# A change to a kernel

A Trainium2 kernel in raw Bass. Each change is traced through the code before it is run; then its result is given, and at the end why.

## The inputs

From the reference program:

~~~python
D_MODEL = 1024
BATCH = 1
SEQ = 1024
DEPTH = 2
DEC_BATCH = 8
DEC_SEQ = 1
PAST_LEN = 2048
PAGE_SIZE = 128
N_EVEN = (DEPTH + 1) // 2
N_ODD = DEPTH // 2
HA = 4
DA = D_MODEL // (4 * HA)
DVA = 2 * DA
HB = 4
DKB = D_MODEL // (2 * HB)
DVB = D_MODEL // (2 * HB)
C_QKV_B = 2 * HB * DKB + HB * DVB
GDN_CONV = 4
GDN_CHUNK = 64
D_CONV = D_MODEL
CONV_W = 31
D_FF = -(-8 * D_MODEL // (3 * 256)) * 256
NUM_BUCKETS = 32
MAX_DISTANCE = 128
QBLOCK = 128
RMS_EPS = 1e-6
LN_EPS = 1e-5
IN_SIZES = (HA * 2 * DA, HA * 2 * DA, HA * DVA, C_QKV_B, HB * DVB, HB, HB)
IN_COLS = sum(IN_SIZES)
IN_SPLITS = tuple(int(s) for s in np.cumsum(IN_SIZES)[:-1])
MIX_OUT = HA * DVA + HB * DVB
kernel_name = 'hybrid_diffattn_gdn_conformer_step'
~~~

The reference program's inputs, by name, type and shape:

~~~text
x_prompt: float32 [1, 1024, 1024]
x_sample: float32 [8, 1, 1024]
cache_attn_k: float32 [1, 160, 128, 4, 128]
cache_attn_v: float32 [1, 160, 128, 4, 128]
page_table: int32 [8, 16]
state_gdn_conv: float32 [1, 8, 3, 1536]
state_gdn_s: float32 [1, 8, 4, 128, 128]
state_conv_buf: float32 [1, 8, 30, 1024]
norm_mix: float32 [2, 1024]
norm_ffn: float32 [2, 1024]
norm_final: float32 [1024]
w_in: float32 [1, 1024, 3592]
w_out: float32 [1, 1024, 1024]
gdn_conv_w: float32 [1, 4, 1536]
gdn_A_log: float32 [1, 4]
gdn_dt_bias: float32 [1, 4]
gdn_norm_w: float32 [1, 128]
lam_q1: float32 [1, 64]
lam_k1: float32 [1, 64]
lam_q2: float32 [1, 64]
lam_k2: float32 [1, 64]
diff_subln_w: float32 [1, 128]
rel_bias: float32 [32, 4]
conv_w_pw1: float32 [1, 1024, 2048]
conv_b_pw1: float32 [1, 2048]
conv_w_dw: float32 [1, 31, 1024]
conv_b_dw: float32 [1, 1024]
conv_ln_g: float32 [1, 1024]
conv_ln_b: float32 [1, 1024]
conv_w_pw2: float32 [1, 1024, 1024]
conv_b_pw2: float32 [1, 1024]
ffn_w_gate: float32 [2, 1024, 2816]
ffn_w_up: float32 [2, 1024, 2816]
ffn_w_down: float32 [2, 2816, 1024]
~~~

## The kernel

This version passes the check below. Parts that the changes do not touch are left out, as marked.

~~~python
import math
from contextlib import ExitStack
import numpy as np
import concourse.bass as bass
from concourse import mybir
F32, I32, U8, F32R = mybir.dt.float32, mybir.dt.int32, mybir.dt.uint8, mybir.dt.float32r
ALU = mybir.AluOpType
ACT = mybir.ActivationFunctionType
AX = mybir.AxisListType
ds = bass.ds
P = 128
D = 1024
KD = D // P
T = 1024
NB = T // P
B = 8
TT = T + B
NCH = 3
CH = TT // NCH
H = 4
DA = 64
FF = 2816
KF = FF // P
SLAB = KF // 2
CW = 31
GW = 4
CQ = 1536
PAST = 2048
PG = 16
NBUCKET, MAXD = 32, 128
NEG = -1e30
LN_EPS = 1e-5
LAM0 = 0.8 - 0.6 * math.exp(-0.3 * 0)
LEVELS = 7
GL = T + CW - 1 + B
V_MIX0, V_MIX1, V_FFN0, V_FFN1, V_FIN, V_BA, V_BG, V_BDW, V_LG, V_LB, V_BPW2, V_WDW = range(12)
NV = V_WDW + CW
# ... lines 38 to 42 left out
def shape_constants():
    i = np.arange(P)
    ident = np.eye(P, dtype=np.float32)
    triu = (i[:, None] <= i[None, :]).astype(np.float32)
    causal = np.where(i[None, :] >= i[:, None], 0.0, NEG).astype(np.float32)
    merge = np.zeros((P, 2, LEVELS, P), np.int32)
# ... lines 49 to 53 left out
    hot = np.zeros((NBUCKET, 384), np.float32)
    for m in range(256):
        hot[bucket(255 - m), m] = 1
    hots = np.zeros((NBUCKET, 3, P), np.float32)
    for r in range(P):
        hots[bucket(P - r), 0, r] = 1
        hots[NBUCKET - 1, 1, r] = 1
        hots[0, 2, r] = 1
    halves = np.zeros((P, 2, P), np.float32)
    halves[:DA, 0] = 1
    halves[DA:, 1] = 1
    return dict(c_ident=ident, c_triu=triu, c_causal=causal, c_merge=merge.reshape(P, -1), c_hot=hot,
                c_hots=hots.reshape(NBUCKET, -1), c_halves=halves.reshape(P, -1))
class Chain:
    def __init__(self, eng, sem):
        self.eng, self.sem, self.n, self.i, self.per = eng, sem, 0, None, 0
    def __call__(self, ins):
        ins.then_inc(self.sem, 1)
        self.n += 1
        self.eng.wait_ge(self.sem, self.n if self.i is None else self.i * self.per + self.n)
    def lagged(self, ins):
        ins.then_inc(self.sem, 1)
        self.n += 1
        self.eng.wait_ge(self.sem, self.n - 1 if self.i is None else self.i * self.per + (self.n - 1))
    def settle(self):
        self.eng.wait_ge(self.sem, self.n if self.i is None else self.i * self.per + self.n)
    def enter(self, i, per_round):
        self.i, self.per, self.start = i, per_round, self.n
    def leave(self, rounds):
        assert self.n - self.start == self.per, (self.n - self.start, self.per)
        self.n = self.start + rounds * self.per
        self.i = None
class Marks:
    def __init__(self, sem, **steps):
        self.sem, self.steps = sem, steps
    def wait(self, eng, name, n=1):
        before = list(self.steps)[:list(self.steps).index(name)]
        eng.wait_ge(self.sem, sum(self.steps[x] for x in before) + n)
class Gemm:
    def __init__(self, sems, rounds, last=(2, 5, 8, 11)):
        self.full, self.free = sems["full"], sems["free"]
        self.last = last
        self.per, self.rounds = last[3] + 1, rounds
        self.jobs0 = sems["jobs"]
        sems["jobs"] += self.per * rounds
    def grant(self, eng, parities):
        if self.jobs0 == 0:
            for p in parities:
                eng.sem_inc(self.free[p], 3)
    def wait_bank(self, pe, i, j):
        pe.wait_ge(self.free[j % 2], i * (self.per // 2) + (self.jobs0 // 2 + j // 2 + 1))
    def wait_full(self, eng, i, j):
        eng.wait_ge(self.full, i * self.per + (self.jobs0 + j + 1))
    def wait_read(self, eng, i, j):
        self.wait_pair(eng, i, j, j % 2)
    def wait_pair(self, eng, i, j, parity):
        eng.wait_ge(self.free[parity], i * (self.per // 2) + (self.jobs0 // 2 + j // 2 + 4))
    def wait_all_read(self, eng):
        for p in (0, 1):
            eng.wait_ge(self.free[p], 3 + (self.jobs0 + self.rounds * self.per) // 2)
def build(nc, a, o):
    with ExitStack() as ctx:
        def sb(name, shape, dt=F32):
            return ctx.enter_context(nc.sbuf_tensor(name, shape, dt))
        def sem(name):
            return ctx.enter_context(nc.semaphore(name))
        bank = ctx.enter_context(nc.psum_tensor("bank", [P, 8, 512], F32))
        place = {"res_a": -(-nc.sbuf_base // 32) * 32}
        res_a = sb("res_a", [P, KD, TT])
        res_b = sb("res_b", [P, KD, TT])
        place["big"] = -(-nc.sbuf_base // 32) * 32
        big = sb("big", [P, KF * TT])
        place["wring"] = -(-nc.sbuf_base // 32) * 32
        wring = sb("wring", [P, 4, SLAB, P])
        def rounded(name, where, off, shape):
            return nc.alloc_sbuf_tensor_at(name, shape, F32R, offset=place[where] + 4 * off)
        tmp = sb("tmp", [P, 4, CH])
        rstd = sb("rstd", [P, NCH, CH])
        ident = sb("ident", [P, P])
        ones = sb("ones", [P, P])
        triu = sb("triu", [P, P])
        causal = sb("causal", [P, P])
        merge = sb("merge", [P, 2, LEVELS, P], U8)
        halves = sb("halves", [P, 2, P])
        vec = sb("vec", [P, KD, NV])
        gcw = sb("gcw", [P, 12, GW])
        gst = sb("gst", [P, 12, B, GW - 1])
        sbias = sb("sbias", [P, 3, H])
        gate0 = sb("gate0", [P, 2, H])
        hw = sb("hw", [P, 2])
        lam = sb("lam", [P, 8])
        pages = sb("pages", [1, P], I32)
        aw = sb("aw", [P, B, PG, H])
        gnew = sb("gnew", [P, 12, GW - 1 + B])
        wba = sb("wba", [P, KD, 2 * H])
        sq = sb("sq", [P, 12, B])
        probs = sb("probs", [P, B, PG, 2 * H])
        state = sb("state", [P, H, P])
        state_flat = state[:].rearrange("p h e -> p (h e)")
        small = sb("small", [P, 512])
        park = nc.dram_tensor("park", (P, KD * TT), F32, kind="Internal")
        brow = nc.dram_tensor("brow", (P, H, 384), F32, kind="Internal")
        decay_rows_out = nc.dram_tensor("decay_rows", (NB * H, P), F32, kind="Internal")
        def tiles(n0, n):
            return big[:, n0 * TT:(n0 + n) * TT].rearrange("p (n t) -> p n t", n=n)
        def flat(off, *shape, parts=P):
            n = int(np.prod(shape))
            v = big[0:parts, off:off + n]
            names = "abc"[:len(shape)]
            if len(shape) == 1:
                return v
            return v.rearrange(f"p ({' '.join(names)}) -> p {' '.join(names)}", **{k: s for k, s in zip(names[1:], shape[1:])})
# ... lines 166 to 181 stand in the diff
        ones_set = sem("ones_set")
        xt_full = sem("xt_full")
        xt_act = sem("xt_act")
        xt_dve = sem("xt_dve")
        set_mm = sem("set_mm")
        lam_prod = sem("lam_prod")
        set_dve = sem("set_dve")
        lam_exp = sem("lam_exp")
        bias_io = sem("bias_io")
        dve_step, pool_step = sem("dve_step"), sem("pool_step")
        w_in = [sem(f"w_in{s}") for s in range(4)]
        w_rounds = [0, 0]
        n_sq, n_acc = sem("n_sq"), sem("n_acc")
        n_mm = sem("n_mm")
        n_log = sem("n_log")
        n_rstd = sem("n_rstd")
        n_out = sem("n_out")
# ... lines 199 to 224 stand in the diff
            if q >= 2:
                pe.wait_ge(n_log, q - 1)
            for u in range(2):
                mm = pe.matmul(bank[:, 6 + q % 2, 0:CH], ones[:, :], tmp[:, u, :], start=(u == 0), stop=(u == 1))
            mm.then_inc(n_mm, 1)
        def norm_root(act, nn, c, eps=1e-6):
            q = 3 * nn + c
            act.wait_ge(n_mm, q + 1)
            act.activation(rstd[:, c, :], bank[:, 6 + q % 2, 0:CH], ACT.Ln, scale=1.0 / D, bias=eps).then_inc(n_log, 1)
            act.wait_ge(n_log, q + 1)
            act.activation(rstd[:, c, :], rstd[:, c, :], ACT.Exp, scale=-0.5).then_inc(n_rstd, 1)
        def norm_apply(dve, nn, c, x, out, wv):
            dve.wait_ge(n_rstd, 3 * nn + c + 1)
            for k in range(KD):
                dve.scalar_tensor_tensor(out[:, k, chunk(c)], x[:, k, chunk(c)], vcol(wv, k), rstd[:, c, :],
                                         ALU.mult, ALU.mult).then_inc(n_out, 1)
        def load_slab(sp, g, i, s, source, before):
            if not isinstance(i, int):
                g.wait_full(sp, i, g.last[s] - g.per)
            elif i:
                g.wait_full(sp, i - 1, g.last[s])
            elif before is not None:
                before.wait_full(sp, before.rounds - 1, before.last[s])
            w = source(i, s)
            sp.dma_start(wring[:, s, 0:w.shape[1], :], w).then_inc(w_in[s], 16)
        def stream(sp, g, source, before, room={}):
            for s in range(4):
                if s in room:
                    room[s]()
                load_slab(sp, g, 0, s, source, before)
            with sp.Fori(1, g.rounds) as i:
                for s in range(4):
                    load_slab(sp, g, i, s, source, before)
        def job(pe, g, i, j, slots, rhs):
            g.wait_bank(pe, i, j)
            total, k = sum(n for _, n in slots), 0
            for s, n in slots:
                for kk in range(n):
                    mm = pe.matmul(bank[:, j % 6, 0:CH], wring[:, s, kk, :], rhs(k, j), start=(k == 0), stop=(k == total - 1))
                    k += 1
            mm.then_inc(g.full, 1)
# ... lines 266 to 280 stand in the diff
        g_att = Gemm(g_sems, 3)
        w_in0 = a["w_in"].rearrange("e k n -> (e k) n")
# ... lines 283 to 301 stand in the diff
                    (pages[:], a["page_table"].rearrange("(o b) g -> o (b g)", o=1)),
                    (gate0[:, 0, :], a["gdn_A_log"].broadcast_to([P, H])), (gate0[:, 1, :], a["gdn_dt_bias"].broadcast_to([P, H])),
# ... lines 304 to 412 stand in the diff
        def pool_part1(pool, step):
# ... lines 414 to 419 stand in the diff
        skv_copied = sem("skv_copied")
        skv_out = sem("skv_out")
        ktok = flat(21600, 2, 512)
        vtok = res_a[:].rearrange("p k t -> p (k t)")[:, 4 * TT:4 * TT + NB * 512].rearrange("p (n e) -> p n e", n=NB)
        skv = flat(16480, 2, 512, parts=B)
        def kv_pe(pe):
            g_att.wait_all_read(pe)
            for n in range(NB):
                for kv in range(2):
                    if n >= 2:
                        pe.wait_ge((k_copied, v_copied)[kv], n - 1)
                    for h in range(H):
                        mm = pe.transpose(bank[:, 2 * (n % 2) + kv, h * P:(h + 1) * P], qkv[:, 4 + 4 * kv + h, n * P:(n + 1) * P], ident[:, :])
                    mm.then_inc(kv_full, 1)
            for kv in range(2):
                for h in range(H):
                    mm = pe.transpose(bank[0:B, 4 + kv, h * P:(h + 1) * P], qkv[:, 4 + 4 * kv + h, T:TT], ident[:, :])
            mm.then_inc(kv_full, 1)
        def kv_act(act):
            for n in range(NB):
                act.wait_ge(kv_full, 2 * n + 1)
                if n >= 2:
                    act.wait_ge(k_out[n % 2], 16 * (n // 2))
                act.activation(ktok[:, n % 2, :], bank[:, 2 * (n % 2), :], ACT.Copy).then_inc(k_copied, 1)
        def kv_dve(dve):
            for n in range(NB):
                dve.wait_ge(kv_full, 2 * n + 2)
                if n == 0:
                    dve.wait_ge(x_parked, 16)
                dve.tensor_copy(vtok[:, n, :], bank[:, 2 * (n % 2) + 1, :]).then_inc(v_copied, 1)
            dve.wait_ge(kv_full, 2 * NB + 1)
            dve.tensor_copy(skv[:, 0, :], bank[0:B, 4, :])
            dve.tensor_copy(skv[:, 1, :], bank[0:B, 5, :]).then_inc(skv_copied, 1)
            dve.tensor_copy(sq[:], qkv[:, :, T:TT]).then_inc(skv_copied, 1)
        def kv_sp(sp):
            kp = o["new_k_prompt"].rearrange("e o (n p) h d -> (e o n) p (h d)", p=P)
            vp = o["new_v_prompt"].rearrange("e o (n p) h d -> (e o n) p (h d)", p=P)
# ... lines 457 to 464 left out
        mix = res_a
        PROB2 = 2 * SLAB * P
        prob = [flat(12384, 2, T), flat(12384 + 2 * T, 2, T),
                wring[:].rearrange("p s k n -> p (s k n)")[:, PROB2:PROB2 + 2 * T].rearrange("p (m t) -> p m t", m=2)]
        wT = flat(16480, 2, NB, P)
        biasT = flat(18528, H, 256)
        qs, ks = flat(19552, T), flat(20576, T)
        osb = flat(21600, NB, P)
        osq = tmp[:].rearrange("p s c -> p (s c)")[:, 0:NB * P].rearrange("p (n e) -> p n e", n=NB)
# ... lines 474 to 487 left out
        def att_pool(pool):
            pool.wait_ge(n_out, 1)
            pool.dma_start(biasT, bass.AP(tensor=brow, offset=P - 1, ap=[[H * 384 - 1, P], [384, H], [1, 256]])).then_inc(bias_io, 16)
            g_att.wait_all_read(pool)
            with pool.Fori(0, H) as h:
                pool.wait_ge(z_late, 16 * h + 2)
                pool.wait_ge(z_early, 12 * h + 2)
                pool.tensor_copy(qs, big[:, ds(h * TT, T)])
                pool.tensor_copy(far, sbias[:, 1, ds(h, 1)])
                pool.tensor_copy(ks, big[:, ds((h + 4) * TT, T)]).then_inc(head_in, 1)
        def att_pe(pe):
            pe.sem_inc(at_full, 3)
            pe.sem_inc(pv_full, 2)
# ... lines 501 to 503 left out
            def scores(h, i):
                for m in range(2):
# ... lines 506 to 508 left out
                    elif i >= 3:
                        pe.wait_ge(z_early, 12 * h + 2 * (i - 3) + m + 3)
                    L = (i + 1) * P
                    for c0 in range(0, L, 512):
                        c1 = min(L, c0 + 512)
                        mm = pe.matmul(pbank[:, 1024 * m + c0:1024 * m + c1], qs[DA * m:DA * (m + 1), i * P:(i + 1) * P],
                                       ks[DA * m:DA * (m + 1), c0:c1], start=True, stop=True)
                    mm.then_inc(s_full, 1)
            def turn_weights(h, i):
                pe.wait_ge(a_full, 8 * h + i + 1)
                for gi, b0, b1 in groups(i):
                    pe.wait_ge(at_copied, 12 * h + gi + 1)
                    for b in range(b0, b1 + 1):
                        mm = pe.transpose(bank[:, 4 + gi % 2, (b - b0) * P:(b - b0 + 1) * P], prob[i % 3][:, 0, b * P:(b + 1) * P], ident[:, :])
# ... lines 523 to 556 left out
        def att_act(act):
            act.sem_inc(z_early, 2)
            act.sem_inc(at_copied, 2)
# ... lines 560 to 562 left out
            def early(h, i):
                for m in range(2):
                    act.wait_ge(z_late, 16 * h + 2 * i + m + 3)
                    act.activation(prob[i % 3][:, m, 0:(i - 1) * P], pbank[:, 1024 * m:1024 * m + (i - 1) * P],
                                   ACT.Identity, bias=far, scale=DA ** -0.5).then_inc(z_early, 1)
# ... lines 568 to 572 left out
            def copy_turned(h, b):
                act.wait_ge(pv_full, 8 * h + b + 1)
                for gi, b0, b1 in groups(b):
                    act.wait_ge(at_full, 12 * h + gi + 4)
                    act.activation(wT[:, b % 2, b0:b1 + 1, :], bank[:, 4 + gi % 2, 0:(b1 - b0 + 1) * P].rearrange("p (n q) -> p n q", q=P),
                                   ACT.Copy).then_inc(at_copied, 1)
            def output(h):
                act.wait_ge(pv_full, 8 * h + NB + 2)
                for b in range(2):
                    act.activation(osb[:, 4 * b:4 * b + 4, :], bank[:, 6 + b, :].rearrange("p (n q) -> p n q", q=P), ACT.Copy).then_inc(o_copied, 1)
# ... lines 583 to 614 left out
        def att_dve(dve, step):
            dve.sem_inc(z_late, 2)
            step(dve.tensor_scalar(hw[:, 0:1], hw[:, 0:1], 1.0 - LAM0, None, ALU.mult))
            dve.sem_inc(o_read, 1)
            dve.wait_ge(bias_io, 32)
            def late_max(h, i):
# ... lines 621 to 623 left out
                for m in range(2):
                    dve.wait_ge(s_full, 16 * h + 2 * i + m + 1)
                    dve.scalar_tensor_tensor(prob[i % 3][:, m, L0:L], pbank[:, 1024 * m + L0:1024 * m + L], DA ** -0.5,
                                             big[:, ds(h * 256 + (18528 + 256 - (L - L0)), L - L0)], ALU.mult, ALU.add).then_inc(z_late, 1)
# ... lines 628 to 632 left out
            def combine(h, b):
# ... lines 634 to 640 left out
                dve.sem_inc(a_full, 1)
# ... lines 642 to 666 left out
            dve.sem_inc(kpage_used, 3)
# ... lines 668 to 719 left out
        def load_pages(sp, cache, b, pair, slot):
            for u in range(2):
                page = sp.value_load(pages[0:1, ds(b * PG + (2 * pair + u), 1)], min_val=0, max_val=cache.shape[1] - 1)
                src = cache.rearrange("e n p h d -> (e n) p (h d)")[ds(page, 1)].rearrange("o p n -> (o p) n")
                sp.dma_start(ring[:, slot, u, :], src).then_inc(page_in[slot], 16)
        def gdn_in_sp(sp):
            sp.dma_start(wba[:], w_in0.rearrange("(k p) n -> p k n", p=P)[:, :, 28 * P:28 * P + 2 * H]).then_inc(ba_in, 16)
# ... lines 727 to 734 left out
        def gdn_in_pe(pe):
# ... lines 736 to 745 left out
            pe.sem_inc(l2_mm, 3)
            def spread_query(b):
# ... lines 748 to 752 left out
                pe.matmul(bank[:, 6 + b % 2, :], ones[:, :], diagq[:, b % 2].rearrange("p h d -> p (h d)"), start=True, stop=True).then_inc(qb_full, 1)
            def gates():
# ... lines 755 to 762 left out
                pe.matmul(bank[:, 4, 64:128], ones[0:2 * H, :], bad.rearrange("p r b -> p (r b)"), start=True, stop=True).then_inc(gcol_marks.sem, 1)
            def gate_sums():
                gcol_marks.wait(pe, "gates_done")
                pe.matmul(bank[:, 4, 128:128 + CC], triu[:, :], small[:, 320:320 + CC], start=True, stop=True)
                pe.matmul(bank[:, 4, 128 + CC:128 + 2 * CC], ones[:, :], small[:, 320:320 + CC], start=True, stop=True).then_inc(gcol_marks.sem, 1)
            def gate_rows():
                gcol_marks.wait(pe, "bge_done")
                pe.transpose(bank[0:CC, 4, 192:192 + P], gcol, ident[:, :]).then_inc(gcol_marks.sem, 1)
            def l2_piece(q):
# ... lines 772 to 775 left out
                pe.matmul(bank[:, 5, 0:u.stop - u.start], ones[:, :], l2_buf[i % 2][:, u], start=True, stop=True).then_inc(l2_mm, 1)
            for J in range(4 * g.per):
# ... lines 778 to 788 left out
                if J == TURN_JOB:
                    sm_dve_marks.wait(pe, "sm_max", 1)
                    pe.transpose(bank[0:X, 4, 192:192 + P], smx, ident[:, :]).then_inc(sm_pe_marks.sem, 1)
                if J == BMAX_JOB:
                    sm_dve_marks.wait(pe, "sm_diag", 1)
                    pe.matmul(bank[:, 4, 320:320 + X], ones[0:X, :], sdiag, start=True, stop=True).then_inc(sm_pe_marks.sem, 1)
                if J == SUM_JOB:
                    sm_dve_marks.wait(pe, "sm_part", 1)
                    pe.matmul(bank[:, 4, 384:384 + X], ones[:, :], ssum, start=True, stop=True).then_inc(sm_pe_marks.sem, 1)
# ... lines 798 to 801 left out
                pe.wait_ge(g.free[J % 2], g.jobs0 // 2 + J // 2 + (2 if J >= 4 else 1))
# ... lines 803 to 806 left out
        def gdn_in_act(act):
            g = g_gdn
            act.preload_act_table_set(LN_EXP)
            act.sem_inc(l2_log, 3)
            for c in range(NCH):
                act.wait_ge(ba_full, c + 1)
                act.activation(ba[:, chunk(c)], bank[0:2 * H, (4, 5, 3)[c], 0:CH], ACT.Copy).then_inc(ba_copied, 1)
            att_act_end(act)
            act.wait_ge(raw_zero, 1)
            def refill(n):
                act.dma_start(wring[:, n % 4, 0:KD, :], cols(w_in0, 12 + n)).then_inc(w_in[n % 4], 16)
            def gates():
                gate_marks.wait(act, "gate_raw", 1)
                act.activation(beta, graw[:, :, 0:H], ACT.Exp, scale=-1.0).then_inc(gate_act, 1)
                act.activation(decay_a, gate0[:, 0, :], ACT.Exp).then_inc(gate_act, 1)
                gate_marks.wait(act, "gate_abs", 1)
                act.activation(gsp, gsp, ACT.Exp, scale=-1.0).then_inc(gate_act, 1)
                act.wait_ge(gate_act, 3)
                act.activation(gsp, gsp, ACT.Ln, bias=1.0).then_inc(gate_act, 1)
            def tap(n, q):
                r = raw[:, n % 2, q:q + T]
                w = gcw[:, n, q:q + 1]
                if q == 0:
                    act.activation(big[:, n * TT:n * TT + T], r, ACT.Copy, scale=w).then_inc(q_tap, 1)
                else:
# ... lines 832 to 834 left out
                    act.activation(taps_[m % 2], r, ACT.Copy, scale=w).then_inc(q_tap, 1)
# ... lines 836 to 839 left out
            def squares(i):
# ... lines 841 to 843 left out
                act.activation(l2_buf[i % 2], big[:, i * TT:i * TT + T], ACT.Square).then_inc(l2_sq, NCH)
            def l2_root(q):
# ... lines 846 to 849 left out
                if c == NCH - 1:
                    act.wait_ge(l2_log, 3 + q + 1)
                    act.activation(l2_buf[i % 2], l2_buf[i % 2], ACT.Exp, scale=-0.5, bias=(math.log(P ** -0.5), 0.0)[i // H]).then_inc(l2_inv, NCH)
            for J in range(4 * g.per):
                n, c = J // NCH, J % NCH
                g.wait_full(act, 0, J)
                src = bank[:, J % 4, 0:CH]
                if n < 12:
                    if c == 0 and n >= 2:
                        act.wait_ge(gnew_in, n - 1)
                        act.wait_ge(q_tap, GW * (n - 1))
                    act.activation(raw[:, n % 2, GW - 1 + c * CH:GW - 1 + (c + 1) * CH], src, ACT.Copy).then_inc(g.free[J % 2], 1)
                else:
                    d = tiles(12, H)[:, n - 12, chunk(c)]
                    act.activation(d, src, ACT.Silu).then_inc(g.free[J % 2], 1)
# ... lines 865 to 870 left out
                if J == GCOL_JOB:
                    gcol_marks.wait(act, "gcol_in")
                    act.activation(nseed, small[:, 320:320 + CC], ACT.Exp)
                    act.activation(small[:, 2 * CC:4 * CC], small[:, 0:2 * CC], ACT.Exp).then_inc(gcol_marks.sem, 1)
                if J == ROWS_JOB:
                    gcol_marks.wait(act, "rows_full")
                    act.activation(grows_sb, bank[0:CC, 4, 192:192 + P], ACT.Copy).then_inc(gcol_marks.sem, 1)
                if J == BMAX_JOB:
                    sm_dve_marks.wait(act, "sm_exp_in", 1)
                    act.activation(own, own, ACT.Exp).then_inc(sm_exp, 1)
                    act.activation(pflat, pflat, ACT.Exp).then_inc(sm_exp, 1)
# ... lines 882 to 896 left out
        def gdn_in_pool(pool):
            pool.wait_ge(skv_copied, 2)
            pool.wait_ge(pv_full, 8 * H + 2)
            pool.sem_inc(l2_out, 3)
# ... lines 901 to 911 left out
            for n in range(12):
                for j in (NCH * n + 1, NCH * n + 2):
                    g_gdn.wait_read(pool, 0, j)
                pool.tensor_copy(gnew[:, n, :], raw[:, n % 2, T:RAW]).then_inc(gnew_in, 1)
                d = big[:, n * TT:n * TT + T]
                for q in range(1, GW):
                    m = 3 * n + q - 1
                    pool.wait_ge(q_tap, GW * n + q + 1)
# ... lines 920 to 929 left out
        def page_sum(dve, g):
# ... lines 931 to 937 left out
            dve.sem_inc(wait_carrier, 1)
# ... lines 939 to 947 left out
        def gdn_in_dve(dve, step):
            dve.wait_ge(v_out, 16 * NB)
            dve.memset(raw[:, :, 0:GW - 1], 0.0).then_inc(raw_zero, 1)
            dve.wait_ge(ot_full, H)
            dve.sem_inc(kpage_used, 1)
            dve.tensor_tensor(qkp.rearrange("p (h b) -> p h b", h=H), sq[:, 0:H, :], sq[:, H:2 * H, :], ALU.mult).then_inc(sm_dve_marks.sem, 1)
            def heads_sum(p):
                b, pp = p // 8, p % 8
                dve.tensor_reduce(pflat[:, b * (PG * 2 * H) + 16 * pp:b * (PG * 2 * H) + 16 * (pp + 1)],
                                  ring[:, pp % 4].rearrange("p u (x d) -> p (u x) d", d=DA), AX.X, ALU.add).then_inc(kpage_used, 1)
# ... lines 958 to 968 left out
            def gates_in():
                dve.wait_ge(ba_copied, NCH)
                dve.tensor_tensor(bad, ba[:, T:TT].unsqueeze(1).to_broadcast([2 * H, 2 * H, B]),
                                  ident[0:2 * H, 0:2 * H].unsqueeze(2).to_broadcast([2 * H, 2 * H, B]), ALU.mult).then_inc(gate_marks.sem, 1)
            def gates_raw():
# ... lines 974 to 976 left out
                dve.sem_inc(gate_marks.sem, 1)
# ... lines 978 to 1007 left out
            def samples_conv():
                dve.wait_ge(gnew_in, 12)
                e = tiles(0, 12)[:, :, T:TT]
                for q in range(GW):
                    src = gst[:, :, :, q] if q < GW - 1 else gnew[:, :, GW - 1:GW - 1 + B]
# ... lines 1013 to 1040 left out
            dve.tensor_scalar(sdiag, ident[0:X, 0:X], smt, None, ALU.mult).then_inc(sm_dve_marks.sem, 1)
# ... lines 1042 to 1045 left out
            dve.tensor_tensor(probs[:], probs[:], mb, ALU.subtract).then_inc(sm_dve_marks.sem, 1)
# ... lines 1047 to 1057 left out
            dve.sem_inc(sm_dve_marks.sem, 1)
            dve.sem_inc(vpage_used, 8)
# ... lines 1060 to 1088 left out
        rows = [prod[:, 512 * n:512 * (n + 1)].rearrange("p (h t) -> p h t", h=H) for n in range(2)]
# ... lines 1090 to 1110 left out
        def chunk_sp(sp):
# ... lines 1112 to 1120 left out
            for n in range(3, KD):
                if n >= 4:
                    sp.wait_ge(w_in[n % 4], 16 * (g_att.rounds + g_gdn.rounds + 1))
                out_sp(sp, n)
            x_back_sp(sp)
        def chunk_pool(pool):
            def load_rows(c):
# ... lines 1128 to 1130 left out
                src = bass.AP(tensor=decay_rows_out, offset=c * H * P, ap=[[0, P], [1, H * P]])
                pool.dma_start(rows[c % 2].rearrange("p h t -> p (h t)"), src).then_inc(row_in[c % 2], 16)
            def identity(c):
                if c >= 2:
                    pool.wait_ge(x_full[c % 2], xs(c - 2, NL - 1))
                pool.tensor_copy(inv[c % 2], ident[:].unsqueeze(1).to_broadcast([P, H, P])).then_inc(inv_id, 1)
# ... lines 1137 to 1230 left out
        def x_back_sp(sp):
            sp.wait_ge(sn_full, NB)
            sp.wait_ge(state_up, NB + 1)
            for c in range(NCH):
                src = park.ap().rearrange("p (k t) -> p k t", k=KD)
# ... lines 1236 to 1707 left out
        def bridge_act(act, g, f, cut):
            def ready(c, m):
                j = 4 * c + 2 * m % 4
                for par in range(2):
                    g.wait_pair(act, m // 2, j, par)
# ... lines 1713 to 1728 left out
        def out_pe(pe):
# ... lines 1730 to 1760 left out
            def rows():
                s_dve.wait(pe, "vn_s", 1)
                s_act.wait(pe, "sa_log", 1)
                pe.transpose(bank[0:U, 5, 0:P], s_vn, ident[:, :])
                pe.transpose(bank[0:U, 5, P:2 * P], s_k, ident[:, :]).then_inc(s_pe.sem, 1)
# ... lines 1766 to 1828 left out
        def out_act(act, f, cut):
            def ready(c, m):
                for par in range(2):
                    out_read(act, KD * c + 2 * m + par)
# ... lines 1833 to 2000 left out
        def ffn_sp(sp, f, before):
            wg, wu, wd = (a[n][f.layer] for n in ("ffn_w_gate", "ffn_w_up", "ffn_w_down"))
            def load(i, u, dst):
                if u < 4:
                    src = cols((wg, wu)[u % 2], i * 2 + u // 2)
# ... lines 2006 to 2071 left out
        def ffn_act(act, f, before, nxt):
# ... lines 2073 to 2106 left out
            def ready(c, m):
                for par in range(2):
                    g.wait_pair(act, g.rounds - 1, f.UP + KD * c + 2 * m + par, par)
# ... lines 2110 to 2208 left out
        def pw1_sp(sp):
            source = lambda i, s: cols(w_pw1, i * 2 + (s // 2 + KD * (1 - s % 2)))
# ... lines 2211 to 2218 left out
        def conf_pool(pool, step):
            f0.down.wait_full(pool, f0.down.rounds - 1, f0.UP - 1)
            for u in range(2):
                src = a["state_conv_buf"].rearrange("e b w d -> (e b w) d")[120 * u:120 * (u + 1), :]
# ... lines 2223 to 2297 left out
        def conf_act(act):
# ... lines 2299 to 2317 left out
            def taps(n, q0, q1):
                k = pool_taps(n)
                for q in range(q0, min(q1, k)):
                    at = CW - k + q
                    src, w = glu[:, n, at:at + T], vec[:, n, V_WDW + at:V_WDW + at + 1]
# ... lines 2323 to 2352 left out
            def ready(c, m):
                act.wait_ge(centred, KD * c + 2 * m + 2)
# ... lines 2355 to 2574 left out
~~~

## The check

Each version is built for the chip and then run in the instruction-level simulator with its race detector on. The run must end, and the outputs must be finite and agree with the reference within bounds. A version can fail by a data race, a semaphore race, a deadlock, NaN or inf, wrong values, a read of memory that it has not written, or a refusal by the build. The simulator fills memory that was never written with NaN and refuses most reads of bytes that still belong to an earlier tile.

## Change 1, to the kernel above

~~~diff
--- before.py
+++ after.py
@@ -166,16 +166,18 @@
         def vcol(v, k):
             return vec[:, k, v:v + 1]
         xrows = flat(8192, NB, D)
-        vrows = flat(0, D, parts=NV)
-        grows = flat(1024, CQ, parts=GW)
-        srows = flat(2560, CQ, parts=B * (GW - 1))
-        hot = flat(4096, 384, parts=NBUCKET)
-        hots = flat(4480, 3, P, parts=NBUCKET)
-        xsrows = flat(4864, D, parts=B)
-        rel = flat(5888, H, parts=NBUCKET)
         merge_words = flat(16384, 2 * LEVELS * P).bitcast(I32)
-        lamv = flat(5892, 4, parts=DA)
-        lamp = flat(5896, 2, parts=DA)
+        ROWS = 16384 + 2 * LEVELS * P
+        vrows = flat(ROWS, D, parts=NV)
+        grows = flat(ROWS + D, CQ, parts=GW)
+        srows = flat(ROWS + D + CQ, CQ, parts=B * (GW - 1))
+        hot = flat(ROWS + D + 2 * CQ, 384, parts=NBUCKET)
+        aw_room = aw[:].rearrange("p b g h -> p (b g h)")
+        hots = aw_room[0:NBUCKET, 0:3 * P].rearrange("p (a m) -> p a m", a=3)
+        rel = aw_room[0:NBUCKET, 384:384 + H]
+        lamv = aw_room[0:DA, 392:396]
+        lamp = aw_room[0:DA, 396:398]
+        xsrows = probs[:].rearrange("p b g x -> p (b g x)")[0:B, :]
         bsb = small[0:H, 0:384]
         x_in = [sem("x_in0"), sem("x_in1")]
         ident_in, const_in = sem("ident_in"), sem("const_in")
@@ -199,26 +201,30 @@
         LN_EXP = "natural_log_exp_and_others"
         def chunk(c):
             return slice(c * CH, (c + 1) * CH)
+        def norm_square(act, nn, c, m, x):
+            q = 3 * nn + c
+            if m == 0 and q:
+                act.wait_ge(n_mm, q)
+            elif m == 1 and q:
+                act.wait_ge(n_acc, 3 * q)
+            elif m >= 2:
+                act.wait_ge(n_acc, 3 * q + m - 1)
+            s = 2 * min(m, 1)
+            act.activation(tmp[:, s:s + 2, :], x[:, 2 * m:2 * m + 2, chunk(c)], ACT.Square).then_inc(n_sq, 1)
         def norm_squares(act, nn, c, x, ready=None):
-            q = 3 * nn + c
             for m in range(KD // 2):
                 if ready:
                     ready(c, m)
-                if m == 0 and q:
-                    act.wait_ge(n_mm, q)
-                elif m == 1 and q:
-                    act.wait_ge(n_acc, 3 * q)
-                elif m >= 2:
-                    act.wait_ge(n_acc, 3 * q + m - 1)
-                s = 2 * min(m, 1)
-                act.activation(tmp[:, s:s + 2, :], x[:, 2 * m:2 * m + 2, chunk(c)], ACT.Square).then_inc(n_sq, 1)
+                norm_square(act, nn, c, m, x)
+        def norm_add_one(dve, nn, c, m):
+            q = 3 * nn + c
+            dve.wait_ge(n_sq, 4 * q + m + 1)
+            if m >= 2:
+                dve.wait_ge(n_acc, 3 * q + m - 1)
+            dve.tensor_tensor(tmp[:, 0:2, :], tmp[:, 0:2, :], tmp[:, 2:4, :], ALU.add).then_inc(n_acc, 1)
         def norm_add(dve, nn, c):
-            q = 3 * nn + c
             for m in range(1, KD // 2):
-                dve.wait_ge(n_sq, 4 * q + m + 1)
-                if m >= 2:
-                    dve.wait_ge(n_acc, 3 * q + m - 1)
-                dve.tensor_tensor(tmp[:, 0:2, :], tmp[:, 0:2, :], tmp[:, 2:4, :], ALU.add).then_inc(n_acc, 1)
+                norm_add_one(dve, nn, c, m)
         def norm_mm(pe, nn, c):
             q = 3 * nn + c
             pe.wait_ge(n_acc, 3 * q + 3)
@@ -266,15 +272,6 @@
             return mm
         def wait_slab(pe, i, s):
             pe.wait_ge(w_in[s], 16 * (i + w_rounds[1] + 1))
-        def project_pe(pe, g, x, ready=None):
-            with pe.Fori(0, g.rounds) as i:
-                for s in range(4):
-                    wait_slab(pe, i, s)
-                    for c in range(NCH):
-                        if ready and s == 0:
-                            ready(c)
-                        job(pe, g, i, NCH * s + c, [(s, KD)], lambda k, j: x[:, k, chunk(j % NCH)])
-            w_rounds[1] += g.rounds
         def cols(w, n):
             return w.rearrange("(k p) n -> p k n", p=P)[:, :, ds(n * P, P)]
         g_sems = {"full": sem("job_full"), "free": [sem("bank_free_even"), sem("bank_free_odd")], "jobs": 0}
@@ -283,19 +280,20 @@
         blk = ctx.enter_context(nc.Block())
         def setup_sp(sp):
             xp = a["x_prompt"].rearrange("o (n p) d -> p (o n) d", p=P)
+            def rows(n):
+                sp.dma_start(xrows[:, n, :], xp[:, n, :]).then_inc(x_in[n // 3 > 0], 16)
+            def slab(s):
+                sp.dma_start(wring[:, s, 0:KD, :], cols(w_in0, s)).then_inc(w_in[s], 16)
             sp.dma_start(ident[:], a["c_ident"]).then_inc(ident_in, 16)
-            for n in range(NB):
-                sp.dma_start(xrows[:, n, :], xp[:, n, :]).then_inc(x_in[n // 4], 16)
-            rows = [(a["norm_mix"], V_MIX0, 2), (a["norm_ffn"], V_FFN0, 2), (a["norm_final"].rearrange("(o d) -> o d", o=1), V_FIN, 1),
-                    (a["conv_b_pw1"].rearrange("o (g d) -> (o g) d", g=2), V_BA, 2), (a["conv_b_dw"], V_BDW, 1),
-                    (a["conv_ln_g"], V_LG, 1), (a["conv_ln_b"], V_LB, 1), (a["conv_b_pw2"], V_BPW2, 1),
-                    (a["conv_w_dw"].rearrange("o w d -> (o w) d"), V_WDW, CW)]
-            n = 0
-            for src, r, m in rows:
-                sp.dma_start(vrows[r:r + m, :], src).then_inc(const_in, 16)
-                n += 1
+            for n in range(3):
+                rows(n)
+            slab(0)
+            for n in range(3, NB):
+                rows(n)
+            for n in range(1, 4):
+                slab(n)
             lams = [a[k].rearrange("o (d u) -> (o d) u", u=1) for k in ("lam_q1", "lam_q2", "lam_k1", "lam_k2")]
-            rest = [(xsrows, a["x_sample"].rearrange("b o d -> (b o) d")), (grows, a["gdn_conv_w"].rearrange("o w d -> (o w) d")),
+            rest = [(grows, a["gdn_conv_w"].rearrange("o w d -> (o w) d")),
                     (srows, a["state_gdn_conv"].rearrange("o b w d -> (o b w) d")), (triu[:], a["c_triu"]), (causal[:], a["c_causal"]),
                     (merge_words, a["c_merge"]), (halves[:].rearrange("p a m -> p (a m)"), a["c_halves"]),
                     (hot, a["c_hot"]), (hots.rearrange("p a m -> p (a m)"), a["c_hots"]), (rel, a["rel_bias"]),
@@ -304,109 +302,180 @@
                     (hw[:, 0:1], a["diff_subln_w"].rearrange("o (d u) -> (o d) u", u=1)),
                     (hw[:, 1:2], a["gdn_norm_w"].rearrange("o (d u) -> (o d) u", u=1))]
             rest += [(lamv[:, q:q + 1], lams[q]) for q in range(4)]
+            assert 16 * len(rest) == CONSTS
             for dst, src in rest:
                 sp.dma_start(dst, src).then_inc(const_in, 16)
-                n += 1
-            return 16 * n
-        CONSTS = 16 * (9 + 19)
-        def setup_pe(pe):
-            pe.wait_ge(ident_in, 16)
-            for n in range(NB):
-                pe.wait_ge(x_in[n // 4], 64)
-                if n >= 2:
-                    pe.wait_ge(xt_act, n - 1)
-                    pe.wait_ge(xt_dve, n - 1)
-                for k in range(KD):
-                    mm = pe.transpose(bank[:, 2 * (n % 2) + k // 4, k % 4 * P:(k % 4 + 1) * P], xrows[:, n, k * P:(k + 1) * P], ident[:, :])
-                mm.then_inc(xt_full, 1)
-            pe.wait_ge(const_in, CONSTS)
+        CONSTS = 16 * 18
+        FIRST = 16 * 11
+        def setup_act_loads(act):
+            rows = [(a["norm_mix"], V_MIX0, 2), (a["norm_ffn"], V_FFN0, 2), (a["norm_final"].rearrange("(o d) -> o d", o=1), V_FIN, 1),
+                    (a["conv_b_pw1"].rearrange("o (g d) -> (o g) d", g=2), V_BA, 2), (a["conv_b_dw"], V_BDW, 1),
+                    (a["conv_ln_g"], V_LG, 1), (a["conv_ln_b"], V_LB, 1), (a["conv_b_pw2"], V_BPW2, 1),
+                    (a["conv_w_dw"].rearrange("o w d -> (o w) d"), V_WDW, CW)]
+            for src, r, m in rows:
+                act.dma_start(vrows[r:r + m, :], src).then_inc(ident_in, 16)
+            act.dma_start(xsrows, a["x_sample"].rearrange("b o d -> (b o) d")).then_inc(ident_in, 16)
+        def token_turn(pe, n):
+            if n in (0, 3):
+                pe.wait_ge(x_in[n // 3], (48, 80)[n // 3])
+            if n >= 2:
+                pe.wait_ge(xt_act, n - 1)
+                pe.wait_ge(xt_dve, n - 1)
+            for k in range(KD):
+                mm = pe.transpose(bank[:, 2 * (n % 2) + k // 4, k % 4 * P:(k % 4 + 1) * P], xrows[:, n, k * P:(k + 1) * P], ident[:, :])
+            mm.then_inc(xt_full, 1)
+        def token_copy_act(act, n):
+            act.wait_ge(xt_full, n + 1)
+            act.activation(res_a[:, 0:4, n * P:(n + 1) * P], bank[:, 2 * (n % 2), :].rearrange("p (k t) -> p k t", k=4), ACT.Copy).then_inc(xt_act, 1)
+        def token_copy_dve(dve, n):
+            dve.wait_ge(xt_full, n + 1)
+            dve.tensor_copy(res_a[:, 4:8, n * P:(n + 1) * P], bank[:, 2 * (n % 2) + 1, :].rearrange("p (k t) -> p k t", k=4)).then_inc(xt_dve, 1)
+        def att_dst(i, t, c):
+            return big[:, ds(i * (4 * TT) + (t * TT + c * CH), CH)]
+        def copy_job(eng, i, j, t, c):
+            g_att.wait_full(eng, i, j)
+            if j % 2 == 0:
+                eng.activation(att_dst(i, t, c), bank[:, j % 6, 0:CH], ACT.Copy).then_inc(g_att.free[0], 1)
+            else:
+                eng.tensor_copy(att_dst(i, t, c), bank[:, j % 6, 0:CH]).then_inc(g_att.free[1], 1)
+        def copy_rounds(eng, par):
+            with eng.Fori(1, g_att.rounds) as i:
+                for j in range(par, g_att.per, 2):
+                    copy_job(eng, i, j, j // NCH, j % NCH)
+        x_parked = sem("x_parked")
+        def pe_part1(pe):
+            g = g_att
+            def small_turns():
+                pe.wait_ge(const_in, CONSTS)
+                pe.wait_ge(n_log, 2)
+                for k in range(12):
+                    pe.transpose(bank[:, 7, k * GW:(k + 1) * GW], grows[:, k * P:(k + 1) * P], ident[0:GW, 0:GW])
+                R = B * (GW - 1)
+                for k in range(12):
+                    mm = pe.transpose(bank[:, 7, 64 + k * R:64 + (k + 1) * R], srows[:, k * P:(k + 1) * P], ident[0:R, 0:R])
+                mm.then_inc(set_mm, 1)
+            def small_products():
+                pe.wait_ge(n_log, 3)
+                pe.wait_ge(lam_prod, 1)
+                pe.wait_ge(ones_set, 1)
+                for r in range(3):
+                    pe.matmul(bank[:, 6, 448 + r * H:448 + (r + 1) * H], hots[:, r, :], rel, start=True, stop=True)
+                pe.matmul(bank[:, 6, 480:482], ones[0:DA, :], lamp, start=True, stop=True)
+                pe.matmul(bank[0:H, 6, 0:384], rel, hot, start=True, stop=True).then_inc(set_mm, 1)
+            pe.wait_ge(ident_in, FIRST)
+            for n in range(3):
+                token_turn(pe, n)
             for k in range(KD):
                 pe.transpose(bank[:, 4, k * NV:(k + 1) * NV], vrows[:, k * P:(k + 1) * P], ident[0:NV, 0:NV])
-            for k in range(12):
-                pe.transpose(bank[:, 5, k * GW:(k + 1) * GW], grows[:, k * P:(k + 1) * P], ident[0:GW, 0:GW])
             for k in range(KD):
-                pe.transpose(bank[:, 5, 96 + k * B:96 + (k + 1) * B], xsrows[:, k * P:(k + 1) * P], ident[0:B, 0:B])
-            R = B * (GW - 1)
-            for k in range(12):
-                mm = pe.transpose(bank[:, 6, k * R:(k + 1) * R], srows[:, k * P:(k + 1) * P], ident[0:R, 0:R])
+                mm = pe.transpose(bank[:, 4, 384 + k * B:384 + (k + 1) * B], xsrows[:, k * P:(k + 1) * P], ident[0:B, 0:B])
             mm.then_inc(set_mm, 1)
+            for n in range(3, 6):
+                token_turn(pe, n)
+            pe.wait_ge(ones_set, 1)
+            norm_mm(pe, 0, 0)
+            for n in range(6, NB):
+                token_turn(pe, n)
             pe.wait_ge(xt_act, NB)
-            for r in range(3):
-                pe.matmul(bank[:, 0, 192 + r * H:192 + (r + 1) * H], hots[:, r, :], rel, start=True, stop=True)
-            pe.wait_ge(lam_prod, 1)
-            pe.wait_ge(ones_set, 1)
-            pe.matmul(bank[:, 0, 256:258], ones[0:DA, :], lamp, start=True, stop=True)
-            pe.matmul(bank[0:H, 7, 0:384], rel, hot, start=True, stop=True).then_inc(set_mm, 1)
-        def setup_act(act):
-            for n in range(NB):
-                act.wait_ge(xt_full, n + 1)
-                act.activation(res_a[:, 0:4, n * P:(n + 1) * P], bank[:, 2 * (n % 2), :].rearrange("p (k t) -> p k t", k=4), ACT.Copy).then_inc(xt_act, 1)
-            act.wait_ge(set_dve, 1)
-            act.activation(lam[:, 2:4], lam[:, 0:2], ACT.Exp).then_inc(lam_exp, 1)
-        def setup_dve(dve, step):
+            pe.wait_ge(xt_dve, NB + 1)
+            for c in range(NCH):
+                for s in range(4):
+                    if c == 0:
+                        wait_slab(pe, 0, s)
+                    if s == 0:
+                        pe.wait_ge(n_out, KD * (c + 1))
+                    job(pe, g, 0, 4 * c + s, [(s, KD)], lambda k, j: res_b[:, k, chunk(j // 4)])
+                    if c == 0 and s in (0, 2):
+                        norm_mm(pe, 0, 1 + s // 2)
+                    if c == 1 and s == 1:
+                        small_turns()
+                    if c == 1 and s == 3:
+                        small_products()
+            with pe.Fori(1, g.rounds) as i:
+                for s in range(4):
+                    wait_slab(pe, i, s)
+                    for c in range(NCH):
+                        job(pe, g, i, NCH * s + c, [(s, KD)], lambda k, j: res_b[:, k, chunk(j % NCH)])
+            w_rounds[1] += g.rounds
+        def act_part1(act):
+            act.preload_act_table_set(LN_EXP)
+            setup_act_loads(act)
+            for n in range(3):
+                token_copy_act(act, n)
+            act.wait_ge(xt_act, 3)
+            act.wait_ge(xt_dve, 3)
+            for m in range(KD // 2):
+                if m >= 2:
+                    token_copy_act(act, 1 + m)
+                norm_square(act, 0, 0, m, res_a)
+            token_copy_act(act, 5)
+            norm_root(act, 0, 0)
+            token_copy_act(act, 6)
+            token_copy_act(act, 7)
+            act.wait_ge(xt_act, NB)
+            act.wait_ge(xt_dve, NB + 1)
+            norm_squares(act, 0, 1, res_a)
+            norm_root(act, 0, 1)
+            norm_squares(act, 0, 2, res_a)
+            norm_root(act, 0, 2)
+            g_att.grant(act, [0])
+            for j in range(0, g_att.per, 2):
+                copy_job(act, 0, j, j % 4, j // 4)
+                if j == 8:
+                    act.wait_ge(set_dve, 1)
+                    act.activation(lam[:, 2:4], lam[:, 0:2], ACT.Exp).then_inc(lam_exp, 1)
+            copy_rounds(act, 0)
+        def dve_part1(dve, step):
             dve.memset(ones[:], 1.0).then_inc(ones_set, 1)
-            for n in range(NB):
-                dve.wait_ge(xt_full, n + 1)
-                dve.tensor_copy(res_a[:, 4:8, n * P:(n + 1) * P], bank[:, 2 * (n % 2) + 1, :].rearrange("p (k t) -> p k t", k=4)).then_inc(xt_dve, 1)
-            dve.wait_ge(const_in, CONSTS)
-            dve.tensor_tensor(lamp, lamv[:, 0:2], lamv[:, 2:4], ALU.mult).then_inc(lam_prod, 1)
+            for n in range(4):
+                token_copy_dve(dve, n)
+            norm_add_one(dve, 0, 0, 1)
+            token_copy_dve(dve, 4)
+            norm_add_one(dve, 0, 0, 2)
+            token_copy_dve(dve, 5)
             dve.wait_ge(set_mm, 1)
-            dve.tensor_copy(vec[:].rearrange("p k v -> p (k v)"), bank[:, 4, 0:KD * NV])
-            dve.tensor_copy(gcw[:].rearrange("p k v -> p (k v)"), bank[:, 5, 0:12 * GW])
-            dve.tensor_copy(res_a[:, :, T:TT], bank[:, 5, 96:96 + KD * B].rearrange("p (k b) -> p k b", k=KD))
-            dve.tensor_copy(gst[:].rearrange("p k b w -> p (k b w)"), bank[:, 6, 0:12 * B * (GW - 1)])
-            dve.wait_ge(set_mm, 2)
-            dve.tensor_copy(sbias[:].rearrange("p r h -> p (r h)"), bank[:, 0, 192:192 + 3 * H])
-            dve.tensor_copy(merge[:].rearrange("p a l m -> p (a l m)"), merge_words)
-            dve.memset(bsb[:, 256:384], NEG)
-            dve.tensor_copy(bsb[:, 0:256], bank[0:H, 7, 0:256])
-            step(dve.tensor_copy(lam[:, 0:2], bank[:, 0, 256:258]))
-            dve.sem_inc(set_dve, 1)
+            step(dve.tensor_copy(vec[:].rearrange("p k v -> p (k v)"), bank[:, 4, 0:KD * NV]))
+            step(dve.tensor_copy(res_a[:, :, T:TT], bank[:, 4, 384:384 + KD * B].rearrange("p (k b) -> p k b", k=KD)))
+            norm_add_one(dve, 0, 0, 3)
+            token_copy_dve(dve, 6)
+            token_copy_dve(dve, 7)
+            dve.sem_inc(xt_dve, 1)
+            norm_apply(dve, 0, 0, res_a, res_b, V_MIX0)
+            norm_add(dve, 0, 1)
+            norm_apply(dve, 0, 1, res_a, res_b, V_MIX0)
+            norm_add(dve, 0, 2)
+            norm_apply(dve, 0, 2, res_a, res_b, V_MIX0)
+            g_att.grant(dve, [1])
+            for j in range(1, g_att.per, 2):
+                copy_job(dve, 0, j, j % 4, j // 4)
+                if j == 1:
+                    dve.wait_ge(const_in, CONSTS)
+                    dve.tensor_tensor(lamp, lamv[:, 0:2], lamv[:, 2:4], ALU.mult).then_inc(lam_prod, 1)
+                    dve.tensor_copy(merge[:].rearrange("p a l m -> p (a l m)"), merge_words)
+                if j == 5:
+                    dve.wait_ge(set_mm, 2)
+                    dve.tensor_copy(gcw[:].rearrange("p k v -> p (k v)"), bank[:, 7, 0:12 * GW])
+                    dve.tensor_copy(gst[:].rearrange("p k b w -> p (k b w)"), bank[:, 7, 64:64 + 12 * B * (GW - 1)])
+                if j == 7:
+                    dve.wait_ge(set_mm, 3)
+                    dve.tensor_copy(sbias[:].rearrange("p r h -> p (r h)"), bank[:, 6, 448:448 + 3 * H])
+                    dve.memset(bsb[:, 256:384], NEG)
+                    dve.tensor_copy(bsb[:, 0:256], bank[0:H, 6, 0:256])
+                    step(dve.tensor_copy(lam[:, 0:2], bank[:, 6, 480:482]))
+                    dve.sem_inc(set_dve, 1)
             dve.wait_ge(lam_exp, 1)
             step(dve.tensor_tensor(lam[:, 4:5], lam[:, 3:4], lam[:, 2:3], ALU.subtract))
             step(dve.tensor_scalar(lam[:, 5:6], lam[:, 4:5], LAM0, None, ALU.subtract))
-        qkv = tiles(0, 12)
-        def copy_out(eng, g, par, rounds, dst):
-            g.grant(eng, [par])
-            with eng.Fori(0, rounds) as i:
-                for j in range(par, g.per, 2):
-                    g.wait_full(eng, i, j)
-                    d = dst(i, j // NCH, j % NCH)
-                    if par == 0:
-                        eng.activation(d, bank[:, j % 6, 0:CH], ACT.Copy).then_inc(g.free[0], 1)
-                    else:
-                        eng.tensor_copy(d, bank[:, j % 6, 0:CH]).then_inc(g.free[1], 1)
-        def att_dst(i, t, c):
-            return big[:, ds(i * (4 * TT) + (t * TT + c * CH), CH)]
-        x_parked = sem("x_parked")
-        def pe_part1(pe):
-            setup_pe(pe)
-            for c in range(NCH):
-                norm_mm(pe, 0, c)
-            project_pe(pe, g_att, res_b, lambda c: pe.wait_ge(n_out, KD * (c + 1)))
-        def act_part1(act):
-            setup_act(act)
-            act.wait_ge(xt_dve, NB)
-            act.wait_ge(set_dve, 1)
-            act.preload_act_table_set(LN_EXP)
-            norm_squares(act, 0, 0, res_a)
-            for c in range(NCH):
-                norm_root(act, 0, c)
-                if c < NCH - 1:
-                    norm_squares(act, 0, c + 1, res_a)
-            copy_out(act, g_att, 0, 3, att_dst)
-        def dve_part1(dve, step):
-            setup_dve(dve, step)
-            dve.wait_ge(xt_act, NB)
-            norm_add(dve, 0, 0)
-            for c in range(NCH):
-                if c < NCH - 1:
-                    norm_add(dve, 0, c + 1)
-                norm_apply(dve, 0, c, res_a, res_b, V_MIX0)
-            copy_out(dve, g_att, 1, 3, att_dst)
+            copy_rounds(dve, 1)
         def sp_part1(sp):
             setup_sp(sp)
-            stream(sp, g_att, lambda i, s: cols(w_in0, i * 4 + s), None)
+            source = lambda i, s: cols(w_in0, i * 4 + s)
+            for s in range(4):
+                g_att.wait_full(sp, 0, 8 + s)
+                sp.dma_start(wring[:, s, 0:KD, :], source(1, s)).then_inc(w_in[s], 16)
+            for s in range(4):
+                g_att.wait_full(sp, 1, g_att.last[s])
+                sp.dma_start(wring[:, s, 0:KD, :], source(2, s)).then_inc(w_in[s], 16)
             sp.wait_ge(n_out, NCH * KD)
             sp.dma_start(park.ap(), res_a[:].rearrange("p k t -> p (k t)")).then_inc(x_parked, 16)
             sp.wait_ge(x_parked, 16)
@@ -414,6 +483,7 @@
             pool.wait_ge(set_dve, 1)
             pool.dma_start(brow.ap().rearrange("q h m -> h q m"), bsb.unsqueeze(1).to_broadcast([H, P, 384])).then_inc(bias_io, 16)
             pool.wait_ge(bias_io, 16)
+        qkv = tiles(0, 12)
         kv_full, k_copied, v_copied = sem("kv_full"), sem("k_copied"), sem("v_copied")
         k_out = [sem("k_out0"), sem("k_out1")]
         v_out = sem("v_out")
~~~

### Trace

1. The hunks, in order.
- Staging: `vrows`, `grows`, `srows`, `hot` move to `big` from `ROWS`. `hots`, `rel`, `lamv`, `lamp` move into `aw`, and `xsrows` into `probs`.
- Norm helpers: `norm_square` and `norm_add_one` are split out. Semaphores `n_sq`, `n_acc`, `n_mm`; buffer `tmp`.
- `project_pe` is removed.
- `setup_sp`: `x_in` is regrouped 3 and 5, first slabs load early (`w_in`), and `const_in` is now 18 loads.
- `setup_act_loads`: ten loads on the ACT queue onto `ident_in`.
- `token_turn` and its copies: banks 0-3, `xt_full`, `xt_act`, `xt_dve`.
- `pe_part1`: banks 4, 6, 7, jobs of round 0 in order `4 * c + s`, with norm matmuls between them.
- `act_part1`, `dve_part1`: squares, roots, grants and copies are interleaved.
- `sp_part1`: slab refills by hand. `qkv` is defined later.

2. Staging space. `big` holds 22 * 1032 = 22704 words. `ROWS` = 16384 + 1792 = 18176. `vrows` ends at 19200, `grows` at 20736, `srows` at 22272, `hot` at 22656. `xrows` covers 8192 to 16384. Round 0 of `att_dst` writes words 0 to 4127 and round 2 ends at 12384, so the late-read constants stay clear. Round 1 ends at 8256, over the first 64 words of `xrows`, whose transposes precede those jobs on PE. `aw` has 8*16*4 = 512 words per partition and the last view ends at 398. `probs` has 1024 words, exactly `xsrows`. Sizes close.

3. Load counts. `ident_in`: ident, nine row loads, `xsrows` = 11, and `FIRST = 16 * 11`. `const_in`: grows, srows, triu, causal, merge, halves, hot, hots, rel, pages, two gate0, two hw, four lams = 18, and `CONSTS = 16 * 18`. `x_in[0]` gets 48 and `x_in[1]` gets 80, which are the values in `(48, 80)[n // 3]`. Each is waited for at its full total, which is what the Trainium skill's DMA page requires for landed data.

4. Token transposes against chunk 0. ACT copies tokens 0-2, then waits `xt_act` 3 and `xt_dve` 3. Chunk 0 is columns 0-343 and three tokens cover 384. Squares m=0 and m=1 run, and `n_sq` = 2. DVE has copied 0-3 (turn 3 needs `xt_act` and `xt_dve` 2) and adds m=1, so `n_acc` = 1. ACT copies token 3 and does square m=2 at `n_acc >= 1`. DVE copies token 4 (turn 4 needs 3 and 3) and adds m=2 at `n_sq >= 3`. ACT copies token 4 and does square m=3 at `n_acc >= 2`. DVE copies token 5, takes `set_mm >= 1`, fills `vec` and the sample columns under `step`, and adds m=3. `n_acc` = 3.

5. First root. PE after turn 5 passes `ones_set` and runs `norm_mm(pe, 0, 0)`, so `n_mm` = 1. ACT, after copying token 5, passes `norm_root(act, 0, 0)`, so `n_rstd` = 1. Turn 6 needs `xt_act >= 5` and turn 7 needs `xt_act >= 6`. ACT's copies through token 5 precede the root, so no cycle forms here.

6. Does `dve.sem_inc(xt_dve, 1)` run ahead of copy 7? It may, since the PSUM page separates sequencer increments from completions. The remaining waits on it ask for `NB + 1` = 9, which needs all eight copies' own increments too. The sample columns are covered by `step`'s wait, issued before it. Closed by the total of nine. DVE's read of its own columns in `norm_apply` is ordered through ACT's `xt_dve` wait and then `n_rstd`.

7. Chunk 1. DVE applies chunk 0, `n_out` = 8, then waits in `norm_add(dve, 0, 1)`. ACT passes `xt_act >= 8` and `xt_dve >= 9`. Its squares go: m=0 at `n_mm >= 1`, m=1 at `n_acc >= 3`, m=2 at 4, m=3 at 5. DVE's adds take `n_acc` to 6. ACT then enters `norm_root(act, 0, 1)` with q = 1: `act.wait_ge(n_mm, q + 1)`, that is `n_mm >= 2`.

8. Who raises `n_mm` to 2? On PE, `norm_mm(pe, 0, 1 + s // 2)` at c=0, s=0, placed after `job(pe, g, 0, 4 * c + s, ...)`. Before it PE passes `wait_slab(pe, 0, 0)` (slab 0 was loaded by `slab(0)`) and `n_out >= 8`. Then `job` calls `g.wait_bank(pe, 0, 0)`, which is `free[0] >= 0 * 6 + (0 + 0 + 1)` = 1.

9. Who raises `free[0]` from 0? `grant` adds 3 since `jobs0 == 0`, and even-job copies add 1 each. In ACT's stream the order is `norm_root(act, 0, 1)`, `norm_squares(act, 0, 2, res_a)`, `norm_root(act, 0, 2)`, and only then `g_att.grant(act, [0])`. `grant` emits `eng.sem_inc` at the point of call, so that increment sits behind ACT's wait for `n_mm >= 2`. The even copies come later still. DVE grants only parity 1, also after all applies. The printed `pool_part1` and `sp_part1` increment neither.

10. Could the old order have hidden this? There PE ran all three `norm_mm` before `project_pe`, so ACT reached its grant inside `copy_out` without any job having run. Now `norm_mm(0, 1)` lies behind job 0. The cycle is: PE waits `free[0] >= 1`, held by ACT's grant; ACT waits `n_mm >= 2`, held by PE behind job 0. No timing avoids it. DVE stalls too, in `norm_add(dve, 0, 2)`, for squares of chunk 2.

11. The remaining places, supposing the grants came. SP refills slab s at `full >= 9 + s`, after job 8 + s, its last reader in round 0. `small_turns` follows job 5 on PE and DVE waits `set_mm >= 2` after copying job 5. `small_products` follows job 7, and its `lam_prod` comes from DVE at j=1. Bank 7 is guarded by `n_log >= 2` and bank 6 by `n_log >= 3`. Bank 4 ends at column 448 of 512, and job 4 comes after DVE's reads, ordered by `xt_dve >= 9`. None of these adds an earlier fault. The later users of `aw` and `probs` are partly left out and are not reached.

12. Weighing. The accesses before the stall are ordered. The first failure is the cycle of steps 8 to 10, certain on every schedule and very early in the kernel: PE at job 0, ACT at the root of chunk 1. The forecast is a deadlock.

Verdict before the run: it deadlocks (chance of passing: 3 in 100).

### Result

The version deadlocked.

~~~text
DeadlockException: Deadlock detected!
simulate(): machine quiescent with 57 timeline(s) still parked — deadlock:
  core 0 I-100: parked on SemWait { wait: SyncWait { sync_type: semaphore, id: 125, ant_name: Some("job_full"), wait_mode: sem_ge_imm, wait_value: Some(9), wait_reg: None }, receive_overhead_ns: 0 }
  core 0 I-11148: parked on SemWait { wait: SyncWait { sync_type: semaphore, id: 123, ant_name: Some("n_rstd"), wait_mode: sem_ge_imm, wait_value: Some(2), wait_reg: None }, receive_overhead_ns: 7 }
  core 0 I-15365: parked on SemWait { wait: SyncWait { sync_type: semaphore, id: 110, ant_name: Some("set_dve"), wait_mode: sem_ge_imm, wait_value: Some(1), wait_reg: None }, receive_overhead_ns: 8 }
[cut]
~~~

## Trying a fix

Steps 8 to 10 found it: SP is parked on `job_full` 9, DVE's `norm_apply` of chunk 1 on `n_rstd` 2, and `set_dve` 1 never comes; the message is cut there. Both grants must precede their engine's chunk-1 waits, since job 1 needs parity 1.

~~~diff
--- before.py
+++ after.py
@@ -415,9 +415,9 @@
             act.wait_ge(xt_act, NB)
             act.wait_ge(xt_dve, NB + 1)
+            g_att.grant(act, [0])
             norm_squares(act, 0, 1, res_a)
             norm_root(act, 0, 1)
             norm_squares(act, 0, 2, res_a)
             norm_root(act, 0, 2)
-            g_att.grant(act, [0])
             for j in range(0, g_att.per, 2):
                 copy_job(act, 0, j, j % 4, j // 4)
@@ -441,4 +441,5 @@
             token_copy_dve(dve, 7)
             dve.sem_inc(xt_dve, 1)
+            g_att.grant(dve, [1])
             norm_apply(dve, 0, 0, res_a, res_b, V_MIX0)
             norm_add(dve, 0, 1)
@@ -446,5 +447,4 @@
             norm_add(dve, 0, 2)
             norm_apply(dve, 0, 2, res_a, res_b, V_MIX0)
-            g_att.grant(dve, [1])
             for j in range(1, g_att.per, 2):
                 copy_job(dve, 0, j, j % 4, j // 4)
~~~

Each parity's 3 credits let jobs 0 to 5 start, so both norm matmuls get through; job 6 needs `free[0]` 4, from ACT's copy of job 0 after the last root. Early credit exposes no bank, because PE first waits for `xt_act` 8 and `xt_dve` 9, and the latter follows the bank 4 reads. Totals are unchanged. The remaining risk is a left-out user of `aw`, `probs` or `const_in` that the deadlock hid. Chance of passing: 84 in 100.

The patched version passed the check.

The run confirms that the deadlock is gone and that nothing it hid fails the simulator's check; the patched version was not run on a chip. The patch cures the fault, adds no order and gives up nothing. "Both grants must precede their engine's chunk-1 waits" is too strong: ACT's must precede its wait for `n_mm` 2, DVE's only its wait for `n_rstd` 3, in chunk 2. Neither move was run alone.

## Why change 1 failed

A wait never ends when the increment that it needs stands behind another wait that depends on work queued after the first. The rule comes from the code: `grant` issues its `sem_inc` in the caller's stream. The Trainium skill's page on debugging hangs names unsatisfiable semaphore waits as a cause, so a chip would hang too. Parity 1 holds its own cycle, through `norm_mm` of chunk 2 behind jobs 1 and 2. Before the change, all three `norm_mm` preceded every job.

The trace in hindsight. Steps 8 to 10 decided it. Step 10 is false in "DVE stalls too, in `norm_add(dve, 0, 2)`, for squares of chunk 2": DVE meets `norm_apply(dve, 0, 1, ...)` first and parks on `n_rstd` 2. The pass of the patched version supports, for the simulator, the staging space, load counts and `xt_dve` total of steps 2, 3 and 6. Step 9 relied on `pool_part1`, whose `def` line stands in the kernel and whose body stands in the diff. The partly left-out users of `aw` and `probs` in step 11 were not traced.

To carry over. When matmul jobs are moved ahead of another stage's work on the same queue, find where each engine issues the initial bank credits, for each parity, and check that no wait before that point depends on work now queued behind a job that needs that parity's credit.
